# A change to a kernel

A Trainium2 kernel in raw Bass. Each change is traced through the code before it is run; then its result is given, and at the end why.

## The inputs

From the reference program:

~~~python
D_MODEL = 2048
BATCH = 1
SEQ = 256
DEPTH = 2
HEAD_DIM = 128
A_WIDTH = D_MODEL // 2
A_GROUPS = A_WIDTH // 128
CHUNK = 128
B_HEADS = (D_MODEL // 2) // HEAD_DIM
B_WIDTH = B_HEADS * HEAD_DIM
DILATED_PAIRS = ((128, 1), (512, 4), (2048, 16))
ATT_BLOCK = 128
C_HEADS = D_MODEL // HEAD_DIM
C_WIDTH = C_HEADS * HEAD_DIM
D_FF = 4 * D_MODEL
N_EVEN = (DEPTH + 1) // 2
N_ODD = DEPTH // 2
RMS_EPS = 1e-6
LN_EPS = 1e-5
kernel_name = "hybrid_gmlp_dilated_stickbreak_trunk"
_drawn_inputs = setup_inputs
def setup_inputs(seed: int = 0) -> dict:
    key = jax.random.key(seed)
    ks = jax.random.split(key, 16)
    f32 = jnp.float32
    def nrm(k, shape, scale):
        return jax.random.normal(k, shape, f32) * scale
    def gain(k, shape):
        return 1.0 + 0.02 * jax.random.normal(k, shape, f32)
    return {
        "x": jax.random.normal(ks[0], (BATCH, SEQ, D_MODEL), f32),
        "norm_pre_mix": gain(ks[1], (DEPTH, D_MODEL)),
        "norm_post_mix": gain(ks[2], (DEPTH, D_MODEL)),
        "norm_pre_ffn": gain(ks[3], (DEPTH, D_MODEL)),
        "norm_post_ffn": gain(ks[4], (DEPTH, D_MODEL)),
        "ab_w_in": nrm(ks[5], (N_EVEN, D_MODEL, 2 * A_WIDTH + 3 * B_WIDTH), D_MODEL ** -0.5),
        "sgu_ln_g": gain(ks[6], (N_EVEN, A_WIDTH)),
        "sgu_ln_b": nrm(ks[7], (N_EVEN, A_WIDTH), 0.02),
        "sgu_w": nrm(ks[8], (N_EVEN, A_GROUPS, CHUNK, CHUNK), CHUNK ** -0.5),
        "sgu_b": 1.0 + nrm(ks[9], (N_EVEN, A_GROUPS, CHUNK), 0.1),
        "ab_w_out": nrm(ks[10], (N_EVEN, A_WIDTH + B_WIDTH, D_MODEL), (A_WIDTH + B_WIDTH) ** -0.5),
        "sb_w_in": nrm(ks[11], (N_ODD, D_MODEL, 3 * C_WIDTH), D_MODEL ** -0.5),
        "sb_w_out": nrm(ks[12], (N_ODD, C_WIDTH, D_MODEL), C_WIDTH ** -0.5),
        "ffn_w1": nrm(ks[13], (DEPTH, D_MODEL, D_FF), D_MODEL ** -0.5),
        "ffn_w2": nrm(ks[14], (DEPTH, D_FF, D_MODEL), D_FF ** -0.5),
    }
def setup_inputs(seed=0):
    import zlib
    import numpy as np
    out = dict(_drawn_inputs(seed))
    spreads = {}
    factors = {'norm_post_mix': 2.941,
     'norm_pre_ffn': 3.245,
     'norm_post_ffn': 10.363,
     'sgu_ln_g': 6.931,
     'sgu_ln_b': 7.124}
    for name, (base, spread) in spreads.items():
        noise = np.random.default_rng([zlib.crc32(name.encode()), seed]).standard_normal(out[name].shape)
        drawn = base * np.exp(spread * noise) if base else spread * noise
        out[name] = __import__('jax').numpy.asarray(drawn.astype(out[name].dtype))
    for name, factor in factors.items():
        out[name] = (out[name] * factor).astype(out[name].dtype)
    return out
~~~

## The kernel

This version passes the check below. Parts that the changes do not touch are left out, as marked.

~~~python
from contextlib import ExitStack
import numpy as np
import concourse.bass as bass
from concourse import mybir
F32 = mybir.dt.float32
F32R = mybir.dt.float32r
ALU = mybir.AluOpType
ACT = mybir.ActivationFunctionType
AX = mybir.AxisListType
P = 128
T = 256
TB = T // P
D = 2048
KT = D // P
NC = 512
TICKS = KT // 2
QUARTERS = 4
RING = 4
# ... lines 19 to 27 left out
HG = 4
# ... lines 29 to 33 left out
TRI = 3 * P
FAR = 1e30
ROW_HALVES = [(b, slice(h * D // 2, (h + 1) * D // 2)) for b in range(TB) for h in range(2)]
X_PARTS = 4
STORES_SP = ((0, 0, 4, 2), (0, 4, 8, 4), (1, 0, 4, 6), (1, 4, 6, 7), (1, 7, 8, 9))
STORE_ACT = (1, 6, 7, 8)
U_IN0, U_OUT0, U_FFN0, U_IN1, U_OUT1, U_FFN1, UNITS = 0, 10, 14, 46, 58, 62, 94
OUT_ORDER = ([(u, s) for u in range(3) for s in range(6)] + [(u, s) for u in range(3) for s in (6, 7)]
             + [(3, s) for s in range(8)])
OUT_BUF = [0, 1, 2, 0]
OUT_POST = {20: 0, 22: 1, 24: 2}
GATE, GATE_HI, GATE_LO = (5, 7, 10, 12), (6, 9, 11, 13), (6, 9, 11, 13)
# ... lines 46 to 51 stand in the diff
    p = np.arange(P)[:, None]
    j = np.arange(P)[None, :]
    dist = np.concatenate([p - j, p + P - j, p - j], axis=1)
    causal = dist >= 0
    count = (causal & (dist <= 128)).astype(np.float32) + (causal & (dist % 4 == 0)) + (causal & (dist % 16 == 0))
    far = np.where(count > 0, dist, FAR)
    strict = p < j
    keep = np.concatenate([strict, np.ones((P, P), bool), strict], axis=1)
    mask = np.where(keep, 0.0, -FAR)
    suffix = np.where(p >= j, -1.0, 0.0)
    return np.concatenate([suffix, -np.ones((P, P)), far, count, mask], axis=1).astype(np.float32)
def trunk_kernel(nc, x_in, pre_mix, post_mix, pre_ffn, post_ffn, ab_w_in, ln_g, ln_b, sgu_w, sgu_b,
                 ab_w_out, sb_w_in, sb_w_out, ffn_w1, ffn_w2, shapes, out):
    ctx = ExitStack()
    with ctx:
        def sb(name, shape, dt=F32):
            return ctx.enter_context(nc.sbuf_tensor(name, shape, dt))
        def sem(name):
            return ctx.enter_context(nc.semaphore(name))
        x_sb = sb("x_sb", [P, TB, D])
        y_sb = sb("y_sb", [P, TB, D])
# ... lines 73 to 79 left out
        cst = sb("cst", [P, 3 * TRI + 3 * P])
        gpre = sb("gpre", [P, 4 * KT])
        qT = sb("qT", [P, HG, T])
        kT = sb("kT", [P, HG, T])
        v_sb = sb("v_sb", [P, TB, NC])
        soft_hi = sb("soft_hi", [P, 2, TRI], F32R)
        soft_lo = sb("soft_lo", [P, 2, TRI], F32R)
        sum_mats = sb("sum_mats", [P, 2 * P], F32R)
        zs = sb("zs", [P, HG, TRI])
        tmp = sb("tmp", [P, HG, TRI])
        ssy = sb("ssy", [P, TB, 4])
        ssx = sb("ssx", [P, TB, 2])
        rst = sb("rst", [P, 10])
# ... lines 93 to 95 left out
        bn = sb("bn", [P, TB, 2, 6])
        bna = sb("bna", [P, TB, 2])
        mx = sb("mx", [P, 2, HG])
        den = sb("den", [P, 2, HG])
        rden = sb("rden", [P, 2, HG])
        ps = ctx.enter_context(nc.psum_tensor("ps", [P, 8, 512], F32))
        ident = cst[:, 0:P]
        far_c, count_c, mask_c = (cst[:, 3 * P + i * TRI:3 * P + (i + 1) * TRI] for i in range(3))
        act_hi, act_lo = act_pair[:, :, 0, :], act_pair[:, :, 1, :]
        va_n = y_sb[:, 0, :].rearrange("p (b c) -> p b c", b=TB)
        uT = y_sb[:, 1, :].rearrange("p (f t) -> p f t", t=T)
        sgu_nat = v_sb[:, :, :].rearrange("p b (g j) -> p (b g) j", j=P)
        sgu_bb = v_sb[:, :, :].rearrange("p b (g j) -> p (b g) j", j=P)
        sgu_wT = zs[:, :, :].rearrange("p h c -> p (h c)")[:, 0:GROUPS * P].rearrange("p (g i) -> p g i", i=P)
        gain_rows = tmp[0:4 * KT, HG - 1, 0:P]
        q_flat, k_flat = (t[:, :, :].rearrange("p h t -> p (h t)").rearrange("p (b n) -> p b n", b=TB)
                          for t in (qT, kT))
        relu_tok, sq_tok, sq_T = q_flat, k_flat, qT
        q_tok, k_tok = k_flat, y_sb[:, 0, 0:T * HG].rearrange("p (b n) -> p b n", b=TB)
        junk = tmp[:, 0:HG, :].rearrange("p h c -> p (h c)")
        junk_x = zs[:, 0:HG, :].rearrange("p h c -> p (h c)")
# ... lines 117 to 142 left out
        post_done = sem("post_done")
# ... lines 144 to 163 left out
        s_elo0 = sem("s_elo0")
        s_ehi = sem("s_ehi")
        s_elo = sem("s_elo")
        s_y0 = sem("s_y0")
        f_relu, f_sq, f_turned, f_hi, f_half = (sem(n) for n in ("f_relu", "f_sq", "f_turned", "f_hi", "f_half"))
        s_ln = sem("s_ln")
        s_mix, s_sgt, s_gate, s_ghi, s_glo = (sem(n) for n in ("s_mix", "s_sgt", "s_gate", "s_ghi", "s_glo"))
        s_turned = sem("s_turned")
        s_sc = sem("s_sc")
        s_zs = sem("s_zs")
# ... lines 174 to 181 stand in the diff
        s_sp = sem("s_sp")
        s_sums = sem("s_sums")
        s_sphi = sem("s_sphi")
        s_splo = sem("s_splo")
        s_S = sem("s_S")
        s_e = sem("s_e")
        s_a = sem("s_a")
        s_o = sem("s_o")
        s_ohi = sem("s_ohi")
        s_olo = sem("s_olo")
        def store(engine, b, first, end, done):
            engine.wait_ge(s_xupd, 2 * X_PARTS * 3 + done)
            cols = slice(first * D // (2 * X_PARTS), end * D // (2 * X_PARTS))
# ... lines 195 to 197 left out
        def _(sp):
# ... lines 199 to 215 left out
            def load_gain(gain, layer, free_after):
                sp.wait_ge(post_done, free_after)
# ... lines 218 to 259 left out
            sp.dma_start(v_sb[:, :, :].rearrange("p b n -> p (b n)"),
# ... lines 261 to 277 left out
        def _(pool):
            nc.gpsimd.memset(rs_bc[:, :], 0.0).then_inc(s_warm, 1)
            nc.gpsimd.memset(neg_half[:, :], -0.5).then_inc(s_half, 1)
            nc.gpsimd.memset(ident, 0.0).then_inc(s_zero, 1)
            pool.wait_ge(s_zero, 1)
            nc.gpsimd.affine_select(out=ident, in_=ident, compare_op=ALU.not_equal, fill=1.0, base=0,
# ... lines 284 to 286 left out
            def power(cols):
# ... lines 288 to 290 left out
                nc.gpsimd.tensor_tensor(rst[:, cols], rst[:, cols], neg_half[:, 0:cols.stop - cols.start], ALU.pow
# ... lines 292 to 306 left out
        def _(act):
            def conv(u, t):
# ... lines 309 to 315 left out
                nc.scalar.activation(w_hi[:, t % RING, :, :], w_raw[:, t // 2, h:h + 2, :], ACT.Copy
# ... lines 317 to 322 left out
            def unit(u, post, extras=None, first=1):
                for t in range(first, TICKS):
                    for f in (extras or {}).get(t, []):
                        f()
                    conv_at(u, t)
                post()
                for f in (extras or {}).get(TICKS, []):
                    f()
                if not (isinstance(u, int) and u == UNITS - 1):
                    conv(u + 1, 4)
            def unit_finished(u):
                act.wait_ge(pe_ticks, 8 * u + 8)
            def nothing():
                pass
            def split_pair(k, j, part):
                for i in range(2):
                    kt = 2 * j + i
                    last = nc.scalar.activation(act_hi[:, kt, part], ps[:, x_bank(k, j), i * T + part.start:i * T + part.stop],
                                                ACT.Copy, scale=gpre[:, k * KT + kt:k * KT + kt + 1])
# ... lines 342 to 359 left out
            def first_fill():
                def first_kt(kt, landed, done):
                    act.wait_ge(landed, 16)
                    nc.scalar.activation(w_hi[:, kt // 2, kt % 2, :], w_raw[:, 0, kt, :], ACT.Copy).then_inc(done, 1)
# ... lines 364 to 401 left out
                if k < 4:
                    conv(u, 0)
                    conv(u, 1)
                    split_block0(k, 0)
                ready(1)
                square_y(source[1], 3, 1)
                if k < 4:
                    conv(u, 2)
                    split_block0(k, 1)
                    fill(k, u)
# ... lines 412 to 429 stand in the diff
                act.wait_ge(s_zs, 4 * grp + (L0_HEADS + 2 * b + 2))
                nc.scalar.activation(t, z, ACT.Abs).then_inc(s_ab, 1)
                act.wait_ge(s_ab, 3 * pair + 1)
                nc.scalar.activation(t, t, ACT.Exp, scale=-1.0).then_inc(s_ab, 1)
                act.wait_ge(s_ab, 3 * pair + 2)
                nc.scalar.activation(t, t, ACT.Ln, bias=1.0).then_inc(s_ab, 1)
            def l1_soft_hi(b, grp):
                act.wait_ge(s_sp, 2 * grp + (b + 1))
                if b == 1:
                    act.wait_ge(s_S, 2 * grp + 1)
                nc.scalar.activation(soft_hi[:, :, :], tmp[:, 2 * b:2 * b + 2, :], ACT.Copy).then_inc(s_sphi, 1)
            def l1_weights(b, grp):
                z = zs[:, 2 * b:2 * b + 2, :]
                act.wait_ge(s_e, 2 * grp + (b + 1))
                nc.scalar.activation(z, z, ACT.Exp).then_inc(s_a, 1)
            def l1_extras(grp):
                return {1: [lambda: l1_logs(0, grp)], 3: [lambda: l1_logs(1, grp)], 4: [lambda: l1_soft_hi(0, grp)],
# ... lines 447 to 455 stand in the diff
                        act.wait_ge(s_yg, 6 * (u0 == U_OUT1) + 2 * c + 1)
                    square_y(ps[:, 2 * OUT_BUF[c] + b, :], c, b)
            def out_phase(u0, extras, k):
                for t in range(1, 28):
                    for f in extras.get(t, []):
                        f()
                    if t in OUT_POST:
                        act.wait_ge(pe_ticks, 8 * u0 + t)
                        sum_squares_psum(u0, OUT_POST[t])
                    conv_at(u0 + t // 8, t % 8)
# ... lines 466 to 470 left out
                transition(k, u0 + 4, [ps[:, b, :] for b in range(TB)], ready)
            def ffn(u0, layer):
                f0 = 16 * layer
                def squares_of(g, j):
                    u, f = u0 + 8 * g + j, f0 + 4 * g + j
                    unit_finished(u)
                    act.wait_ge(post_done, u)
                    if isinstance(g, int) and g == 0 and j == 0:
                        act.wait_ge(s_pow, POWERS_TO_X[2 * layer + 1])
                    for b in range(TB):
                        last = nc.scalar.activation(relu_tok[:, b, :], ps[:, 2 * (j % 2) + b, :], ACT.Relu,
                                                    scale=rst[:, 6 + b:7 + b])
# ... lines 483 to 485 left out
                def split_hi(g, j):
                    act.wait_ge(f_turned, f0 + 4 * g + (j + 1))
                    for i in range(0, 4, 2):
                        nc.scalar.activation(hid_hi[:, 4 * j + i:4 * j + i + 2, :], sq_T[:, i:i + 2, :], ACT.Copy
                                             ).then_inc(f_hi, 1)
                def group_up(g):
                    for j in range(4):
                        unit(u0 + 8 * g + j, lambda: squares_of(g, j), {3: [lambda: split_hi(g, j - 1)]} if j else None)
                def group_down(g):
                    unit(u0 + 8 * g + 4, nothing, {3: [lambda: split_hi(g, 3)]})
                    with act.Fori(1, 4) as j:
                        unit(u0 + 8 * g + 4 + j, nothing)
# ... lines 498 to 503 left out
                total = [junk[:, b * NC:(b + 1) * NC] for b in range(TB)]
# ... lines 505 to 510 left out
                for j in range(3):
                    def post(j=j):
                        for b in range(TB):
                            act.wait_ge(s_ysum, 6 * layer + 2 * j + b + 1)
                            square_y(total[b], j, b)
                    unit(u + j, post, {3: [lambda: split_hi(FGROUPS - 1, 3)]} if j == 0 else None)
                for t in range(1, 4):
                    conv_at(u + 3, t)
                transition(2 * layer + 2, u + 4, [ps[:, HELD + b, :] for b in range(TB)], ready)
            def load_gain_rows(i, g, l, signal):
                act.dma_start(tmp[i * KT:(i + 1) * KT, HG - 1, 0:P], g[l].rearrange("(k p) -> k p", p=P)
# ... lines 522 to 526 left out
            nc.scalar.activation(gpre[:, 0:KT], ps[:, 0, 0:KT], ACT.Copy).then_inc(s_prep, 1)
# ... lines 528 to 530 left out
            def gelu_v(j):
                unit_finished(j)
                act.wait_ge(s_pow, 1)
                for b in range(TB):
                    last = nc.scalar.activation(va_n[:, b, j * NC:(j + 1) * NC], ps[:, 2 * j + b, :], ACT.Gelu,
                                                scale=rst[:, 6 + b:7 + b])
                last.then_inc(act_post, 1)
            def gelu_u(j):
                unit_finished(2 + j)
                for b in range(TB):
                    last = nc.scalar.activation((q_flat, k_flat)[j][:, b, :], ps[:, 2 * j + b, :], ACT.Gelu,
                                                scale=rst[:, 6 + b:7 + b])
                last.then_inc(act_post, 1)
            def gate_hi(m):
                act.wait_ge(s_gate, m + 1)
                nc.scalar.activation(hid_hi[:, 2 * m:2 * m + 2, :],
                                     gated[m % 2], ACT.Copy).then_inc(s_ghi, 1)
            def small_parts():
                act.wait_ge(s_prepT, 2)
                nc.scalar.activation(gpre[:, KT:4 * KT], ps[:, 5, KT:4 * KT], ACT.Copy).then_inc(s_prep, 1)
            unit(0, lambda: gelu_v(0), first=4)
            unit(1, lambda: gelu_v(1), {6: [small_parts]})
# ... lines 553 to 559 stand in the diff
                act.wait_ge(s_cst, 16)
                nc.scalar.activation(sum_mats[:, :], cst[:, P:3 * P], ACT.Copy).then_inc(s_sums, 1)
            qkv_group(U_IN1, {9: [suffix_matrices]})
            for g in range(1, L1_GROUPS):
                qkv_group(U_IN1 + 3 * g, l1_extras(g - 1))
            out_phase(U_OUT1, l1_extras(L1_GROUPS - 1), 3)
            ffn(U_FFN1, 1)
            store(act, *STORE_ACT)
        @block.vector
        def _(dve):
            steps, powers = [0], [0]
            def chain(ins):
                steps[0] += 1
                ins.then_inc(s_dve, 1)
                dve.wait_ge(s_dve, steps[0])
# ... lines 575 to 584 left out
            def unit(u, post, extras=None, first=1):
                for t in range(first, TICKS):
                    for f in (extras or {}).get(t, []):
                        f()
                    conv_at(u, t)
                post()
                for f in (extras or {}).get(TICKS, []):
                    f()
                if not (isinstance(u, int) and u == UNITS - 1):
                    conv(u + 1, 4)
            def unit_finished(u):
                dve.wait_ge(pe_ticks, 8 * u + 8)
            def rsqrt(dst, src, scale, eps):
                nc.vector.tensor_scalar(dst, src, scale, eps, ALU.mult, ALU.add).then_inc(s_mean, 1)
# ... lines 599 to 609 left out
            def update_cols(b, cols):
                nc.vector.scalar_tensor_tensor(x_sb[:, b, cols], y_sb[:, b, cols], rst[:, 2 + b:3 + b],
# ... lines 612 to 649 left out
            def mean_x(k):
                dve.wait_ge(s_ssx, 4 * (k + 1))
                chain(nc.vector.tensor_reduce(rst[:, 4:6], ssx[:, :, :], AX.X, ALU.add))
                return raise_power(nc.vector.tensor_scalar(rst[:, 6:8], rst[:, 4:6], 1.0 / D, RMS_EPS,
                                                           ALU.mult, ALU.add))
            def turn(dst, src, squares):
                for n in squares:
                    tp, fq = n // 4, n % 4
                    rows = src[32 * tp:32 * tp + 32, :, :].rearrange("p b (h q f) -> p b h q f", h=4, q=4)
                    cols = dst[32 * fq:32 * fq + 32, :, :].rearrange("p h (b q t) -> p b h q t", b=TB, q=4)
                    last = nc.vector.transpose(cols[:, :, :, tp, :], rows[:, :, :, fq, :])
                return last
            def turns(plan, dst, src):
                at, extras = 0, {}
                for t, n in plan.items():
                    extras[t] = [lambda a=at, n=n: turn(dst, src, range(a, a + n))]
                    at += n
                return extras
            def merged(*plans):
                every = {}
                for plan in plans:
                    for t, f in plan.items():
                        every[t] = every.get(t, []) + f
                return every
            def transition(k, u, take):
                dve.wait_ge(s_ssy, 8 * (k - 1) + 6)
                chain(nc.vector.tensor_reduce(rst[:, 0:2], ssy[:, :, 0:3], AX.X, ALU.add))
                chain(nc.vector.tensor_scalar(rst[:, 0:2], rst[:, 0:2], 1.0 / D, RMS_EPS, ALU.mult, ALU.add))
                def mean_y(b):
                    dve.wait_ge(s_ssy, 8 * (k - 1) + 7 + b)
                    return raise_power(nc.vector.tensor_scalar(rst[:, 2 + b:3 + b], ssy[:, b, 3:4], 1.0 / D,
                                                               rst[:, b:b + 1], ALU.mult, ALU.add))
# ... lines 682 to 696 left out
                dve.sem_inc(post_done, 1)
# ... lines 698 to 707 left out
            def l0_scores(h, head):
                dve.wait_ge(s_sc, head + 1)
                dve.wait_ge(s_cst, 16)
                nc.vector.scalar_tensor_tensor(zs[:, h, :], far_c, -(2.0 ** -(head + 1)), ps[:, 4 + h, 0:TRI],
                                               ALU.mult, ALU.add).then_inc(s_zs, 1)
            def halves(t):
                return t[:, :, 0:P], t[:, :, P:TRI]
            def l0_max(grp):
                dve.wait_ge(s_zs, 4 * grp + 4)
                for i, z in enumerate(halves(zs)):
                    nc.vector.tensor_reduce(mx[:, i, :], z, AX.X, ALU.max).then_inc(s_sm, 1)
            def l0_less_max(grp):
                dve.wait_ge(s_sm, 4 * grp + 2)
                for i, z in enumerate(halves(zs)):
                    m = mx[:, i, :].unsqueeze(2).broadcast_to([P, HG, z.shape[2]])
                    nc.vector.tensor_tensor(z, z, m, ALU.subtract).then_inc(s_sm, 1)
            def l0_count(grp):
                dve.wait_ge(s_ex, grp + 1)
                chain(nc.vector.tensor_tensor(zs[:, :, :], zs[:, :, :],
                                              count_c.unsqueeze(1).broadcast_to([P, HG, TRI]), ALU.mult))
            def l0_normalise(grp):
                for i, z in enumerate(halves(zs)):
                    chain(nc.vector.tensor_reduce(den[:, i, :], z, AX.X, ALU.add))
                chain(nc.vector.reciprocal(rden[:, :, :], den[:, :, :]))
# ... lines 732 to 746 stand in the diff
                nc.vector.tensor_tensor(hid_lo[:, bass.ds(tile, 2), :], ps[:, 6 + b, :].rearrange("p (h t) -> p h t", t=T),
                                        hid_hi[:, bass.ds(tile, 2), :].bitcast(F32), ALU.subtract).then_inc(s_olo, 1)
# ... lines 749 to 756 stand in the diff
            def l1_softplus(b, grp):
                dve.wait_ge(s_ab, 6 * grp + 3 * b + 3)
                t = tmp[:, 2 * b:2 * b + 2, :]
                nc.vector.scalar_tensor_tensor(t, zs[:, 2 * b:2 * b + 2, :], 0.0, t, ALU.max, ALU.add).then_inc(s_sp, 1)
            def l1_exponent(b, grp):
                dve.wait_ge(s_S, 2 * grp + (b + 1))
                for z, sums in ((zs[:, 2 * b:2 * b + 2, 0:T], ps[:, 6, :]), (zs[:, 2 * b:2 * b + 2, T:TRI], ps[:, 7, 0:T])):
                    last = nc.vector.tensor_tensor(z, z, sums.rearrange("p (h t) -> p h t", h=2), ALU.add)
                last.then_inc(s_e, 1)
            def l1_soft_lo(b, grp):
                dve.wait_ge(s_sphi, 2 * grp + (b + 1))
                nc.vector.tensor_tensor(soft_lo[:, :, :], tmp[:, 2 * b:2 * b + 2, :], soft_hi[:, :, :].bitcast(F32), ALU.subtract
                                        ).then_inc(s_splo, 1)
            def l1_extras(grp):
                return {3: [lambda: l1_softplus(0, grp)], 6: [lambda: l1_softplus(1, grp), lambda: l1_soft_lo(0, grp)],
# ... lines 772 to 779 stand in the diff
                                                       ALU.mult, *(() if factor is None else (ALU.mult,)))
                    last.then_inc(post_done, 1)
                    if i < 2:
# ... lines 783 to 789 stand in the diff
                    unit(u + i, post, {t - 8 * i: f for t, f in extras.items() if 8 * i < t <= 8 * i + 8})
            def out_phase(u0, extras, k):
                def post(c, t):
                    dve.wait_ge(pe_ticks, 8 * u0 + t)
                    dve.wait_ge(s_gp, 16 * k)
                    cols = slice(c * NC, (c + 1) * NC)
                    for b in (1, 0):
                        if b == 0:
                            dve.wait_ge(s_ssy, 8 * (k - 1) + 2 * c + 1)
                        ins = nc.vector.tensor_tensor(y_sb[:, b, cols], ps[:, 2 * OUT_BUF[c] + b, :], gpost[:, cols],
# ... lines 800 to 803 left out
                    dve.sem_inc(post_done, 1)
                for t in range(1, 28):
                    for f in extras.get(t, []):
# ... lines 807 to 817 left out
            def ffn(u0, layer):
                f0 = 16 * layer
                def turn_squares(g, j):
                    dve.wait_ge(f_sq, f0 + 4 * g + (j + 1))
                    turn(sq_T, sq_tok, range(0, 6))
                def turned(g, j):
                    def split_lo():
                        for i, done in ((0, f_half), (2, post_done)):
# ... lines 826 to 829 left out
                    return {1: [lambda: turn(sq_T, sq_tok, range(6, 11))],
                            2: [lambda: turn(sq_T, sq_tok, range(11, 16)).then_inc(f_turned, 1)], 3: [split_lo]}
                def group_up(g):
                    for j in range(4):
                        unit(u0 + 8 * g + j, lambda: turn_squares(g, j), turned(g, j - 1) if j else None)
                def add_y(g, j):
                    u = u0 + 8 * g + 4 + j
                    if j < 3:
                        unit_finished(u)
                    dve.wait_ge(post_done, u)
                    if j == 3:
                        dve.sem_inc(post_done, 1)
                        return
                    ys = y_sb[:, :, j * NC:(j + 1) * NC]
                    nc.vector.tensor_tensor(ys, ys, bank2(j % 2), ALU.add).then_inc(post_done, 1)
                def group_down(g):
                    for j in range(4):
                        unit(u0 + 8 * g + 4 + j, lambda: add_y(g, j), turned(g, 3) if j == 0 else None)
# ... lines 848 to 856 left out
                total = [junk[:, b * NC:(b + 1) * NC] for b in range(TB)]
# ... lines 858 to 868 left out
                for j in range(3):
                    def post(j=j):
                        unit_finished(u3 + j)
                        dve.wait_ge(post_done, u3 + j)
                        for b in range(TB):
                            complete(j, b)
                        gained(j, 0)
                        gained(j, 1).then_inc(post_done, 1)
                    unit(u3 + j, post, turned(FGROUPS - 1, 3) if j == 0 else None)
                for t in range(1, 4):
                    conv_at(u3 + 3, t)
                def take(b, step):
                    if step == 0:
                        if b == 0:
                            dve.wait_ge(post_done, u3 + 3)
                    else:
                        if b == 0:
                            dve.wait_ge(s_block0, k)
                        else:
                            unit_finished(u3 + 3)
# ... lines 889 to 898 left out
            def stats_v(j):
                dve.wait_ge(act_post, j + 1)
                for b in range(TB):
                    last = nc.vector.bn_stats(bn[:, b, j, :], va_n[:, b, j * NC:(j + 1) * NC])
                last.then_inc(post_done, 1)
            def layernorm_v(step):
                if step == 0:
                    dve.wait_ge(post_done, 2)
                    for b in range(TB):
                        chain(nc.vector.bn_aggr(bna[:, b, :], bn[:, b, :, :]))
                    rsqrt(rst[:, 8:10], bna[:, :, 1], 1.0, LN_EPS)
                    for b in range(TB):
                        nc.vector.tensor_scalar(va_n[:, b, :], va_n[:, b, :], bna[:, b, 0:1], rst[:, 8 + b:9 + b],
                                                ALU.subtract, ALU.mult).then_inc(s_ln, 1)
                else:
                    dve.wait_ge(s_ln, step + 1)
                    dve.wait_ge(s_sgub, 32)
                    g = (lng_b if step == 1 else lnb_b).unsqueeze(1).broadcast_to([P, TB, A_W])
                    nc.vector.tensor_tensor(va_n, va_n, g, ALU.mult if step == 1 else ALU.add).then_inc(s_ln, 1)
            def turn_sgu(first):
                if first == 0:
                    dve.wait_ge(s_tril, 1)
                    dve.wait_ge(s_ssx, 4)
                for n in range(first, first + 4):
# ... lines 923 to 926 left out
                if first == 12:
# ... lines 928 to 930 left out
            def turns_u(j):
                dst, src = uT[:, 4 * j:4 * j + 4, :], (q_flat, k_flat)[j]
                plan = turns({t: 4 for t in range(1, 5)}, dst, src)
                return {**plan, 4: [lambda: turn(dst, src, range(12, 16)).then_inc(post_done, 1)]}
            mixed = junk[:, 0:512].rearrange("p (g c i) -> p g c i", g=2, i=P)
            def gate(m):
                dve.wait_ge(s_mix, m + 1)
                dve.wait_ge(post_done, 4)
# ... lines 939 to 941 left out
                bias = sgu_bb[:, 2 * m:2 * m + 2, :].unsqueeze(2).broadcast_to([P, 2, TB, P])
# ... lines 943 to 946 left out
                                        uT[:, 2 * m:2 * m + 2, :], ALU.mult).then_inc(s_gate, 1)
            def gate_lo(m):
                dve.wait_ge(s_ghi, m + 1)
                nc.vector.tensor_tensor(hid_lo[:, 2 * m:2 * m + 2, :], gated[m % 2],
                                        hid_hi[:, 2 * m:2 * m + 2, :].bitcast(F32), ALU.subtract).then_inc(s_glo, 1)
            mean_x(0)
            unit(0, lambda: stats_v(0), first=4)
            unit(1, lambda: stats_v(1), {t: [lambda t=t: turn_sgu(4 * t - 16)] for t in range(4, 8)})
            unit(2, lambda: turn_u(0), {1 + i: [lambda i=i: layernorm_v(i)] for i in range(3)})
            unit(3, lambda: turn_u(1), turns_u(0))
# ... lines 957 to 963 stand in the diff
            for g in range(1, L1_GROUPS):
                qkv_group(U_IN1 + 3 * g, l1_extras(g - 1), TURNS_L1, lambda h, g=g: l1_scores(h, g))
            out_phase(U_OUT1, l1_extras(L1_GROUPS - 1), 3)
            ffn(U_FFN1, 1)
        @block.tensor
        def _(pe):
            def mm(dst, lhsT, rhs, start, stop):
                return nc.tensor.matmul(dst, lhsT, rhs, start=start, stop=stop, skip_group_check=True)
            def tick_tokens(buf, s, slot, hi, lo, ready, hi_done=(), opens=True):
                pe.wait_ge(lo_ready, ready)
                for i in range(2):
                    kt = 2 * s + i
                    for b in range(TB):
                        dst, tok = ps[:, 2 * buf + b, :], slice(b * P, (b + 1) * P)
                        if b not in hi_done:
                            mm(dst, hi[:, kt, tok], w_hi[:, slot, i, :], opens and kt == 0, False)
                        mm(dst, hi[:, kt, tok], w_lo[:, slot, i, :], False, False)
                        last = mm(dst, lo[:, kt, tok], w_hi[:, slot, i, :], False, kt == KT - 1)
                last.then_inc(pe_ticks, 1)
            def closing_ticks(buf, u, k):
                for b in range(TB):
                    for s in range(4, TICKS):
# ... lines 986 to 992 left out
                        for i in range(2):
                            kt = 2 * s + i
                            dst, tok, slot = ps[:, 2 * buf + b, :], slice(b * P, (b + 1) * P), s % RING
                            mm(dst, hid_hi[:, kt, tok], w_hi[:, slot, i, :], False, False)
                            mm(dst, hid_hi[:, kt, tok], w_lo[:, slot, i, :], False, False)
                            last = mm(dst, hid_lo[:, kt, tok], w_hi[:, slot, i, :], False, kt == KT - 1)
# ... lines 999 to 1002 left out
            def first_ticks():
                def products(s, i, act, w):
                    for b in range(TB):
# ... lines 1006 to 1008 left out
                def first_pair(j):
                    pe.wait_ge(s_x[j], 16)
                    for b in range(TB):
# ... lines 1012 to 1014 left out
                for i in range(2):
                    for b in range(TB):
                        last = nc.tensor.transpose(ps[:, X_BANK[i], i * T + b * P:i * T + (b + 1) * P],
                                                   x_sb[:, b, i * P:(i + 1) * P], ident)
# ... lines 1019 to 1059 left out
            def opening_ticks(k, u, buf):
# ... lines 1061 to 1072 left out
                for i in range(2):
                    for b in range(TB):
# ... lines 1075 to 1077 left out
                for i in range(2):
                    for b in range(TB):
                        last = mm(ps[:, 2 * buf + b, :], act_lo[:, 2 + i, b * P:(b + 1) * P], w_hi[:, 1, i, :], False, False)
                last.then_inc(pe_ticks, 1)
            def unit(u, buf, hi=act_hi, lo=act_lo, fresh=None, extras=None, before=None, closing=None, opens=True):
                need = u if fresh is not None else u - 1
                if not (isinstance(need, int) and need <= 0):
                    pe.wait_ge(post_done, need)
                if fresh == 0:
                    first_ticks()
                elif fresh is not None:
                    opening_ticks(fresh, u, buf)
                for s in range({None: 0, 0: 3}.get(fresh, 2), TICKS):
                    for f in (extras or {}).get(s, []):
                        f()
                    if fresh is not None:
                        late_transposes(fresh, s)
                        pe.wait_ge(s_elo, 8 * fresh + s + 1)
                    if closing and s == 4:
                        closing_ticks(buf, u, closing)
                        break
                    if before is not None:
                        before(s)
                    tick_tokens(buf, s, s % RING, hi, lo, 8 * u + (s + 1), (0,) if fresh and s == 2 else (), opens)
            def transpose_pair(k, j, b):
                for i in range(2):
                    kt = 2 * j + i
                    last = nc.tensor.transpose(ps[:, x_bank(k, j), i * T + b * P:i * T + (b + 1) * P],
                                               x_sb[:, b, kt * P:(kt + 1) * P], ident)
                return last
            def transposes(k, u):
# ... lines 1109 to 1113 left out
                pe.wait_ge(post_done, u - 1)
# ... lines 1115 to 1125 left out
                pe.wait_ge(post_done, u)
# ... lines 1127 to 1155 left out
                        pe.wait_ge(s_elo, 8 * k + j - 5)
                    if k == 0 or j >= 6:
                        transpose_pair(k, j, 0)
                    transpose_pair(k, j, 1).then_inc(s_tr, 1)
            def l0_scores(grp):
                pe.wait_ge(s_turned, grp + 1)
                if grp == 0:
                    pe.wait_ge(s_sgt, 4)
                else:
                    pe.wait_ge(s_olo, 2)
# ... lines 1166 to 1178 stand in the diff
                    mm(ps[:, 6 + b, i * T:(i + 1) * T], v_sb[:, 0, vh], w[:, i, 0:T], i == 0, False)
# ... lines 1180 to 1191 stand in the diff
                for h in range(HG):
                    mm(ps[:, 4 + h, 0:T], kT[:, h, 0:P], qT[:, h, :], True, True)
                    mm(ps[:, 4 + h, T:TRI], kT[:, h, P:T], qT[:, h, P:T], True, True).then_inc(s_sc, 1)
            def l1_suffix(b, grp):
                pe.wait_ge(s_splo, 2 * grp + (b + 1))
                pe.wait_ge(s_sums, 1)
                pe.wait_ge(s_zs, 4 * grp + (L0_HEADS + 4))
                if b == 1:
                    pe.wait_ge(s_e, 2 * grp + 1)
                early = ps[:, 6, :]
# ... lines 1202 to 1204 left out
                for z, first in ((soft_hi, True), (soft_lo, False)):
                    mm(early, suffix_r, z[:, :, 0:T], first, False)
                    mm(early_q1, ones_r, z[:, :, T:TRI], False, not first)
                    last = mm(late, suffix_r, z[:, :, T:TRI], first, not first)
                last.then_inc(s_S, 1)
            def l1_values(grp):
                pe.wait_ge(s_a, 2 * grp + 2)
                for b in range(2):
                    values(b, zs[:, 2 * b:2 * b + 2, :])
# ... lines 1214 to 1216 left out
            def qkv_group(u, extras, fresh=None):
                for i in range(3):
                    unit(u + i, (u + i) % 2, fresh=fresh if i == 0 else None,
                         extras={t - 8 * i: f for t, f in extras.items() if 8 * i <= t < 8 * i + 8})
            def out_phase(u0, extras, ready, third_free):
                for t, (u, s) in enumerate(OUT_ORDER):
                    for f in extras.get(t, []):
                        f()
                    if s == 0:
                        pe.wait_ge(post_done, u0 + (-1, 0, 0, 1)[u])
# ... lines 1227 to 1235 left out
            def ffn(u0, k):
                def up(g, first=0):
                    for j in range(first, 4):
                        unit(u0 + 8 * g + j, j % 2)
                def down(g, first=False, last=False):
                    def squares_ready(s):
                        if s in (0, 2, 4):
                            pe.wait_ge(post_done, u0 + 8 * g + (s // 2 + 1))
                        if s == 6:
                            pe.wait_ge(f_half, 8 * (k - 1) + 4 * g + 4)
                        if s == 7:
                            pe.wait_ge(post_done, u0 + 8 * g + 4)
                    for j in range(4):
                        unit(u0 + 8 * g + 4 + j, HELD // 2 if j == 3 else j % 2, hid_hi, hid_lo, before=squares_ready,
                             closing=k + 1 if last and j == 3 else None, opens=j < 3 or first)
                unit(u0, 0, fresh=k)
                up(0, 1)
                down(0, first=True)
# ... lines 1254 to 1265 left out
            nc.tensor.transpose(ps[:, 0, 0:KT], gain_rows[0:KT], ident[0:KT, 0:KT]).then_inc(s_prepT, 1)
            def small_parts():
                pe.wait_ge(s_rows, 48)
                nc.tensor.transpose(ps[:, 5, 0:4 * KT], gain_rows, ident[0:4 * KT, 0:4 * KT]).then_inc(s_prepT, 1)
            def mix(m):
# ... lines 1271 to 1275 left out
                for i in range(2):
                    g = 2 * m + i
                    for c in range(TB):
# ... lines 1279 to 1281 left out
            unit(0, 0, fresh=0)
            unit(1, 1, extras={5: [small_parts]})
            unit(2, 0)
            unit(3, 1)
            qkv_group(4, {t: [lambda m=m: mix(m)] for m, t in enumerate(MIX)})
            qkv_group(7, l0_extras(0))
# ... lines 1288 to 1291 left out
            out_phase(U_OUT0, l0_extras(1), ready0, (s_zs, L0_HEADS))
# ... lines 1293 to 1295 left out
            qkv_group(U_IN1, {}, fresh=2)
            for g in range(1, L1_GROUPS):
                qkv_group(U_IN1 + 3 * g, l1_extras(g - 1))
# ... lines 1299 to 1304 left out
def kernel(**inputs):
# ... lines 1306 to 1314 left out
    for name, a in arrays.items():
# ... lines 1316 to 1320 left out
~~~

## The check

Each version is built for the chip and then run in the instruction-level simulator with its race detector on. The run must end, and the outputs must be finite and agree with the reference within bounds. A version can fail by a data race, a semaphore race, a deadlock, NaN or inf, wrong values, a read of memory that it has not written, or a refusal by the build. The simulator fills memory that was never written with NaN and refuses most reads of bytes that still belong to an earlier tile.

## Change 1, to the kernel above

~~~diff
--- before.py
+++ after.py
@@ -46,6 +46,8 @@
 MIX = (1, 2, 8, 9)
 TURNS_GATE = {9: 3, 11: 2, 13: 3, 14: 4, 15: 4}
 TURNS_L0 = {11: 4, 12: 4, 13: 4, 14: 4}
+TURNS_L0_LATE = {11: 2, 12: 2, 13: 4, 14: 4, 15: 4}
+VALUES_L0 = (15, 13)
 TURNS_L1 = {9: 2, 10: 2, 11: 4, 12: 2, 13: 4, 14: 2}
 TURNS_K = {17: 4, 18: 4, 19: 4, 20: 4}
 def shape_constants():
@@ -174,8 +176,6 @@
         s_sm = sem("s_sm")
         s_ex = sem("s_ex")
         s_pn = sem("s_pn")
-        s_pT = sem("s_pT")
-        s_pc = sem("s_pc")
         s_pturned = sem("s_pturned")
         s_wturned = sem("s_wturned")
         s_ab = sem("s_ab")
@@ -412,18 +412,13 @@
             def l0_exp(grp):
                 act.wait_ge(s_sm, 4 * grp + 4)
                 nc.scalar.activation(zs[:, :, :], zs[:, :, :], ACT.Exp).then_inc(s_ex, 1)
-            def l0_copy_pT(n):
-                act.wait_ge(s_pT, n + 1)
-                b = 2 * (n % 2)
-                nc.scalar.activation(tmp[:, b:b + 2, :], ps[:, 4 + b:6 + b, 0:TRI], ACT.Copy).then_inc(s_pc, 1)
             def o_hi(n, b, tile):
                 act.wait_ge(s_o, n + 1)
                 nc.scalar.activation(hid_hi[:, bass.ds(tile, 2), :],
                                      ps[:, 6 + b, :].rearrange("p (h t) -> p h t", t=T), ACT.Copy).then_inc(s_ohi, 1)
             def l0_extras(grp):
-                copies = {8: [lambda: l0_copy_pT(2 * grp), lambda: l0_copy_pT(2 * grp + 1)]} if grp == 0 else {}
-                return {3: [lambda: l0_exp(grp)], **copies,
-                        (10, 13)[grp]: [lambda: o_hi(2 * grp, 0, 8 + 4 * grp), lambda: o_hi(2 * grp + 1, 1, 8 + 4 * grp + 2)]}
+                return {3: [lambda: l0_exp(grp)],
+                        VALUES_L0[grp]: [lambda: o_hi(2 * grp, 0, 8 + 4 * grp), lambda: o_hi(2 * grp + 1, 1, 8 + 4 * grp + 2)]}
             def l1_logs(b, grp):
                 pair = 2 * grp + b
                 z, t = zs[:, 2 * b:2 * b + 2, :], tmp[:, 2 * b:2 * b + 2, :]
@@ -447,9 +442,15 @@
                         9: [lambda: l1_soft_hi(1, grp)], 10: [lambda: l1_weights(0, grp)],
                         13: [lambda: l1_weights(1, grp)],
                         15: [lambda: o_hi(2 * grp + 4, 0, 4 * grp), lambda: o_hi(2 * grp + 5, 1, 4 * grp + 2)]}
-            def qkv_group(u, extras):
+            def scaled(u, dst):
+                unit_finished(u)
+                act.wait_ge(post_done, u)
+                for b in range(TB):
+                    last = nc.scalar.activation(dst[:, b, :], ps[:, 2 * (u % 2) + b, :], ACT.Copy, scale=rst[:, 6 + b:7 + b])
+                last.then_inc(post_done, 1)
+            def qkv_group(u, extras, posts=(nothing, nothing, nothing)):
                 for i in range(3):
-                    unit(u + i, nothing, {t - 8 * i: f for t, f in extras.items() if 8 * i < t <= 8 * i + 8})
+                    unit(u + i, posts[i], {t - 8 * i: f for t, f in extras.items() if 8 * i < t <= 8 * i + 8})
             def sum_squares_psum(u0, c):
                 for b in range(TB):
                     if b:
@@ -553,7 +554,7 @@
             for j in range(2):
                 unit(2 + j, lambda j=j: gelu_u(j))
             qkv_group(4, {t: [lambda m=m: gate_hi(m)] for m, t in enumerate(GATE_HI)})
-            qkv_group(7, l0_extras(0))
+            qkv_group(7, l0_extras(0), (nothing, lambda: scaled(8, k_tok), lambda: scaled(9, v_sb)))
             out_phase(U_OUT0, l0_extras(1), 1)
             ffn(U_FFN0, 0)
             def suffix_matrices():
@@ -732,15 +733,15 @@
                 for i, z in enumerate(halves(zs)):
                     m = rden[:, i, :].unsqueeze(2).broadcast_to([P, HG, z.shape[2]])
                     nc.vector.tensor_tensor(z, z, m, ALU.mult).then_inc(s_pn, 1)
-            def turn_p(first):
+            def turn_p(grp, first, end):
                 if first == 0:
-                    dve.wait_ge(s_pn, 4)
-                for n in range(first, first + 4):
+                    dve.wait_ge(s_pn, 2 * grp + 2)
+                for n in range(first, end):
                     q4, k4 = n // 4, n % 4
                     rows = zs[32 * q4:32 * q4 + 32, :, :].rearrange("p h (c k f) -> p (h c) k f", c=3, k=4)
                     cols = tmp[32 * k4:32 * k4 + 32, :, :].rearrange("p h (c q t) -> p (h c) q t", c=3, q=4)
                     last = nc.vector.transpose(cols[:, :, q4, :], rows[:, :, k4, :])
-                if first == 12:
+                if end == 16:
                     last.then_inc(s_pturned, 1)
             def o_lo(n, b, tile):
                 dve.wait_ge(s_ohi, n + 1)
@@ -749,8 +750,9 @@
             def l0_extras(grp):
                 return {1: [lambda: l0_max(grp)], 2: [lambda: l0_less_max(grp)], 4: [lambda: l0_count(grp)],
                         5: [lambda: l0_normalise(grp)],
-                        **({t: [lambda t=t: turn_p(4 * t - 24)] for t in range(6, 10)} if grp else {}),
-                        (10, 13)[grp]: [lambda: o_lo(2 * grp, 0, 8 + 4 * grp), lambda: o_lo(2 * grp + 1, 1, 8 + 4 * grp + 2)]}
+                        **({t: [lambda t=t: turn_p(1, 4 * t - 24, 4 * t - 20)] for t in range(6, 10)} if grp else
+                           {t: [lambda t=t: turn_p(0, 2 * t - 12, 2 * t - 10)] for t in range(6, 14)}),
+                        VALUES_L0[grp]: [lambda: o_lo(2 * grp, 0, 8 + 4 * grp), lambda: o_lo(2 * grp + 1, 1, 8 + 4 * grp + 2)]}
             def l1_scores(h, grp):
                 dve.wait_ge(s_sc, 4 * grp + (L0_HEADS + h + 1))
                 nc.vector.tensor_tensor(zs[:, h, :], ps[:, 4 + h, 0:TRI], mask_c, ALU.add).then_inc(s_zs, 1)
@@ -772,8 +774,12 @@
                         9: [lambda: l1_exponent(0, grp)], 10: [lambda: l1_soft_lo(1, grp)],
                         12: [lambda: l1_exponent(1, grp)],
                         15: [lambda: o_lo(2 * grp + 4, 0, 4 * grp), lambda: o_lo(2 * grp + 5, 1, 4 * grp + 2)]}
-            def qkv_group(u, extras, q_plan, scores):
+            def qkv_group(u, extras, q_plan, scores, by_act=()):
                 def scaled(i, dst, factor=None):
+                    if i in by_act:
+                        if i < 2:
+                            dve.wait_ge(post_done, u + (i + 1))
+                        return
                     unit_finished(u + i)
                     for b in range(TB):
                         last = nc.vector.tensor_scalar(dst[:, b, :], ps[:, 2 * ((u + i) % 2) + b, :], rst[:, 6 + b:7 + b], factor,
@@ -783,7 +789,10 @@
                         dve.wait_ge(post_done, u + (i + 1))
                 k_turns = turns(TURNS_K, kT, k_tok)
                 k_turns[20] = [lambda: turn(kT, k_tok, range(12, 16)).then_inc(s_turned, 1)]
-                extras = merged(extras, turns(q_plan, qT, q_tok), k_turns,
+                q_turns = turns(q_plan, qT, q_tok)
+                if by_act:
+                    q_turns[15] = [lambda: chain(turn(qT, q_tok, range(12, 16)))]
+                extras = merged(extras, q_turns, k_turns,
                                 {24: [lambda h=h: scores(h) for h in range(HG)]})
                 for i, post in enumerate((lambda: scaled(0, q_tok, SCALE), lambda: scaled(1, k_tok),
                                           lambda: scaled(2, v_sb))):
@@ -957,7 +966,7 @@
             gates = merged({t: [lambda m=m: gate(m)] for m, t in enumerate(GATE)},
                            {t: [lambda m=m: gate_lo(m)] for m, t in enumerate(GATE_LO)})
             qkv_group(4, merged(turns_u(1), gates), TURNS_GATE, lambda h: l0_scores(h, h))
-            qkv_group(7, l0_extras(0), TURNS_L0, lambda h: l0_scores(h, 4 + h))
+            qkv_group(7, l0_extras(0), TURNS_L0_LATE, lambda h: l0_scores(h, 4 + h), (1, 2))
             out_phase(U_OUT0, l0_extras(1), 1)
             ffn(U_FFN0, 0)
             qkv_group(U_IN1, {7: [lambda: dve.wait_ge(s_pow, POWERS_TO_X[2])]}, TURNS_L0, lambda h: l1_scores(h, 0))
@@ -1166,13 +1175,6 @@
                 for h in range(HG):
                     mm(ps[:, 4 + h, 0:P], qT[:, h, 0:P], kT[:, h, 0:P], True, True)
                     mm(ps[:, 4 + h, P:TRI], qT[:, h, P:T], kT[:, h, :], True, True).then_inc(s_sc, 1)
-            def l0_pT(grp):
-                pe.wait_ge(s_pn, 2 * grp + 2)
-                for h in range(HG):
-                    for c in range(3):
-                        last = nc.tensor.transpose(ps[:, 4 + h, c * P:(c + 1) * P], zs[:, h, c * P:(c + 1) * P], ident)
-                    if h % 2:
-                        last.then_inc(s_pT, 1)
             def values(b, w):
                 for i in range(2):
                     vh = slice((2 * b + i) * P, (2 * b + i + 1) * P)
@@ -1180,12 +1182,12 @@
                     last = mm(ps[:, 6 + b, i * T + P:(i + 1) * T], v_sb[:, 1, vh], w[:, i, T:TRI], False, True)
                 last.then_inc(s_o, 1)
             def l0_values(grp):
-                pe.wait_ge(*((s_pc, 2), (s_pturned, 1))[grp])
+                pe.wait_ge(s_pturned, grp + 1)
                 for b in range(2):
                     values(b, tmp[:, 2 * b:2 * b + 2, :])
             def l0_extras(grp):
-                return {0: [lambda: l0_scores(grp)], **({} if grp else {8: [lambda: l0_pT(grp)]}),
-                        (10, 13)[grp]: [lambda: l0_values(grp)]}
+                return {0: [lambda: l0_scores(grp)],
+                        VALUES_L0[grp]: [lambda: l0_values(grp)]}
             def l1_scores(grp):
                 pe.wait_ge(s_turned, grp + 3)
                 pe.wait_ge(s_olo, 2 * grp + 4)
~~~

### Trace

1. The hunks, in order.
   - The constants gain `TURNS_L0_LATE` and `VALUES_L0 = (15, 13)`.
   - Semaphores `s_pT` and `s_pc` go.
   - ACT drops `l0_copy_pT` (banks 4-7 to `tmp`); `o_hi` for group 0 moves from tick 10 to 15.
   - ACT gains `scaled(u, dst)` and a `posts` argument on `qkv_group`. The call for unit 7 makes ACT write `k_tok` (`y_sb`) from banks 0,1 after unit 8, and `v_sb` from banks 2,3 after unit 9.
   - DVE `turn_p` takes a group and a range, and group 0 uses it at ticks 6..13 (`zs` to `tmp`). `o_lo` moves to 15.
   - DVE `scaled` skips units in `by_act`, and the last q turn is chained.
   - PE drops `l0_pT`; `l0_values` waits on `s_pturned`, at tick 15 for group 0.

2. Turn ranges. For group 0, `turn_p(0, 2 * t - 12, 2 * t - 10)` gives (0,2) at t=6, (6,8) at t=9 and (14,16) at t=13: 16 squares, none twice. `end == 16` holds only at t=13, so `s_pturned` becomes 1 there. Group 1 gives (0,4) to (12,16) at ticks 6..9 and raises it to 2. PE waits `grp + 1`, which is 1 then 2. The `first == 0` wait is `2 * grp + 2`: `l0_normalise` raises `s_pn` by two per group, so 2 covers both group 0 multiplies and 4 both of group 1. The read of `zs` after DVE's own write is therefore held by a semaphore, which matters because the Trainium skill's VectorE page says the drain alone does not make such a read safe.

3. Does the DVE transpose give what the PE transpose gave? `rows` takes partitions 32*q4 and column block k4 of each 128-wide piece; `cols` puts it at partitions 32*k4, column block q4. Each 32x32 block is transposed in place by the instruction, so the whole is a 128x128 transpose for each of the 12 (h, c) pieces, the layout that `values` reads as `w[:, i, 0:T]` and `w[:, i, T:TRI]`. Values agree.

4. Who else holds `tmp` from tick 6? Earlier users are `gain_rows` (read by PE in unit 1) and `mixed` in the gates. DVE has passed `unit_finished(7)`-era waits only at the end of unit 7, but tick 6 comes after its waits for units 4..6 in `scaled`, so PE's unit 1 read is over. `gate_lo(3)` at tick 13 of group 4 waited on `s_ghi` 4, so ACT's `gate_hi` reads are over wherever `gated` lies (its definition is left out). Next, group 1's `turn_p` overwrites `tmp` at out tick 6: DVE's `o_lo` for group 0 waited on `s_ohi` 2, whose `o_hi` waited on `s_o` 2, raised by PE's last reads of `tmp`. Closed.

5. Is there a cycle at tick 15? Before its tick 15 PE runs `l0_values(0)`, waiting on `s_pturned` 1, which DVE raises at its tick 13. Before their own conversions of tick 15 ACT waits `s_o` and DVE waits `s_ohi`. The call `conv(u + 1, 4)` at a unit's end and RING = 4 show conversions running ahead of PE, so PE has what ticks up to 14 need. DVE's tick 13 waits on nothing from PE's tick 15. No cycle.

6. Banks 6,7: `values(0)` overwrites score banks that DVE `l0_scores` read into `zs`. `s_pturned` comes after those reads on DVE through `s_zs`, `s_sm`, `s_ex` and `s_pn`. Group 1 scores wait `s_olo` 2, after ACT and DVE have read banks 6,7. With the PE transposes gone, banks 4-7 have no other user between.

7. `post_done` counts. DVE's `scaled(0, q_tok, SCALE)` at unit 7 makes 8 and waits 8. ACT at unit 8 does `act.wait_ge(post_done, u)` with 8, then raises to 9; at unit 9 it waits 9 and raises to 10. DVE at unit 8 waits `u + (i + 1)` = 9 before reading `k_tok`; at i=2 it neither waits nor increments. Can DVE's next increment run before ACT's 10? Its out-phase `post` waits `pe_ticks` 80 + t with t at least 20. PE enters out unit 1 only with `u0 + (-1, 0, 0, 1)[u]` = 10. So the increments stay in one order and no semaphore race appears.

8. Deadlock at the posts: ACT waits `pe_ticks` 72 after unit 8. Both converters have passed unit 8's ticks by then, and PE unit 8 needs only `post_done` 7. PE unit 9 needs 8. DVE's wait for 9 depends on ACT only. ACT's wait for 80 needs `conv(9, 4)` and later, which DVE issues after 9. It proceeds.

9. Operands of the ACT scale. `ACT.Copy` with a per-partition `scale` is already used in `split_pair`. Input is PSUM fp32, output SBUF fp32, legal for ScalarE. `rst[:, 6 + b:7 + b]` was awaited by `s_pow` 1 in `gelu_v`. Bank choice `2 * (u % 2)` is 0,1 for 8 and 2,3 for 9, matching PE's `(u + i) % 2`. PE reuses banks 0,1 after `post_done` 9 and banks 2,3 after 10. DVE meanwhile reads banks 4-7 only: no collision.

10. ACT's write of `k_tok` against DVE's group 0 turns from `k_tok` (ticks 17..20 of group 4): those precede the DVE instruction that raises `post_done` to 8 on a strict FIFO engine, and the last of them carries `s_turned`, which PE's `l0_scores(0)` awaits in unit 7, before `pe_ticks` 72. Ordered twice. `uT` lies in `y_sb[:, 1, :]`, apart.

11. `v_sb`: ACT's write waits `pe_ticks` 80, after PE's `values(0)` at tick 15 read group 0's `v_sb`. The new reader, `values(1)` at out tick 13, comes after PE's wait for `post_done` 10 at the start of out unit 1 (list index 6). Closed.

12. `q_tok` is `k_flat`, the bytes of `kT`. `k_turns` write `kT` from tick 17 while q turns read it up to 15. Formerly DVE's wait on its own `post_done` 9 closed this; now ACT raises 9. Is the order lost? `q_turns[15] = [lambda: chain(turn(qT, q_tok, range(12, 16)))]` waits on `s_dve` for the last q turn. `TURNS_L0_LATE` has 2+2+4+4 = 12 squares before it, so range(12, 16) fits. The same wait covers `turn_p`'s reads of `zs` before scores rewrite it at 24.

13. Names: `nothing` is defined before it becomes a default; `k_tok`, `v_sb` are outer names. No printed line still uses `s_pT` or `s_pc`. Lines left out, `ready0` among them, cannot be tested, and the verdict does not rest on them.

14. Weighing. The riskiest new access is the overwrite of `kT` by the key turns now that ACT raises `post_done` 9; the chained turn at tick 15 closes it. ACT's `k_tok` write is closed by `post_done` 8 and 9. No fault was found, so the forecast is a pass, with left-out lines as the remaining doubt.

Verdict before the run: it passes the check (chance of passing: 87 in 100).

### Result

The version passed the check. It also gave the right result on a Trainium2 chip.

## Why change 1 passed

A near version failed with a data race:

~~~text
RaceCondition: Single-core race (core 0)
WRITE(kT) without proper synchronization with prior op READ(kT) which is DVE instruction #242, but this WRITE is only synchronized with DVE instructions through #238.
Prior Instruction I-4054 : DVE StreamTranspose out=[dt.float32@qT_set+32:[[1024, 32], [128, 2], [256, 4], [1, 32]]] in=[dt.float32@kT_set+32768:[[1024, 32], [128, 8], [1, 32]]] 
Current Instruction I-4078 : DVE StreamTranspose out=[dt.float32@kT_set+32768:[[1024, 32], [128, 2], [256, 4], [1, 32]]] in=[dt.float32@y_sb_set+32:[[4096, 32], [128, 8], [1, 32]]] 
~~~

From that version to this one:

~~~diff
--- before.py
+++ after.py
@@ -47,5 +47,5 @@
 TURNS_GATE = {9: 3, 11: 2, 13: 3, 14: 4, 15: 4}
 TURNS_L0 = {11: 4, 12: 4, 13: 4, 14: 4}
-TURNS_L0_LATE = {12: 2, 13: 2, 14: 4, 15: 4, 16: 4}
+TURNS_L0_LATE = {11: 2, 12: 2, 13: 4, 14: 4, 15: 4}
 VALUES_L0 = (15, 13)
 TURNS_L1 = {9: 2, 10: 2, 11: 4, 12: 2, 13: 4, 14: 2}
@@ -790,5 +790,8 @@
                 k_turns = turns(TURNS_K, kT, k_tok)
                 k_turns[20] = [lambda: turn(kT, k_tok, range(12, 16)).then_inc(s_turned, 1)]
-                extras = merged(extras, turns(q_plan, qT, q_tok), k_turns,
+                q_turns = turns(q_plan, qT, q_tok)
+                if by_act:
+                    q_turns[15] = [lambda: chain(turn(qT, q_tok, range(12, 16)))]
+                extras = merged(extras, q_turns, k_turns,
                                 {24: [lambda h=h: scores(h) for h in range(HG)]})
                 for i, post in enumerate((lambda: scaled(0, q_tok, SCALE), lambda: scaled(1, k_tok),
~~~

The easiest place to break was `kT`. In `qkv_group`, `q_tok` is `k_flat`, the same bytes as `kT`: query turns read them, then key turns from tick 17 overwrite them.

Before the change, DVE's own `scaled` raised `post_done` to 9 after unit 8 and DVE waited for it, which covered its earlier reads. Now ACT raises 9, so that wait no longer proves that DVE's latest turns have finished.

The new line `q_turns[15] = [lambda: chain(turn(qT, q_tok, range(12, 16)))]` makes DVE wait on `s_dve` for its last query turn.

The near version lacked that line and ran its last four squares at tick 16, after the unit's post. Its message names the pair. I-4054 reads `kT` from partition 32, which the index arithmetic makes query square 4, at tick 14. I-4078 writes `kT` from partition 32: key square 1, at tick 17. Synchronization reached only #238, while the read is #242. Moving the last four squares to tick 15 alone would add no wait; not run.

The rule comes from the message: a later DVE write to bytes that an earlier DVE instruction reads needs a wait or an explicit drain after the read. The VectorE page states a related hazard, read after write, not this write after read.

The trace in hindsight. The forecast was right. Step 12 decided it: it saw that ACT now raises 9, asked whether the order was lost, and closed it with the chained turn that the near version lacks.



The recounts hold: eight pairs of turns from ticks 6 to 13, 12 query squares before tick 15, and `post_done` 8, 9, 10 across units 7 to 9.

Step 5 rested partly on left-out conversion waits; step 4 covered ACT's reads wherever `gated`, whose definition is unprinted, lies. The passing run settles for the simulator that no deadlock or race arises there. The chip run separately gave the right result.

To carry over. When a semaphore increment moves from one engine to another, check what the first engine's wait on it also ordered, such as its own earlier reads of a buffer that it later overwrites.
